# A change to a kernel

A Trainium2 kernel in raw Bass. Each change is traced through the code before it is run; then its result is given, and at the end why.

## The inputs

From the reference program:

~~~python
D_MODEL = 1024
BATCH = 1
SEQ = 256
DEPTH = 2
N_A_LAYERS = DEPTH // 2
N_B_LAYERS = DEPTH - N_A_LAYERS
N_DENSE = (DEPTH + 1) // 2
N_MOE = DEPTH // 2
D_RNN = D_MODEL
RNN_BLOCKS = 8
RNN_BLOCK_W = D_RNN // RNN_BLOCKS
CONV_W = 4
LRU_C = 8.0
HEAD_DIM = 64
N_Q_HEADS = D_MODEL // HEAD_DIM
N_KV_HEADS = 4
GROUP = N_Q_HEADS // N_KV_HEADS
WINDOW = 128
BLOCK = 128
ROPE_THETA = 10000.0
D_FF = 3 * D_MODEL
N_EXPERTS = 8
TOP_K = 2
D_FF_EXPERT = 7 * D_MODEL // 2
EPS = 1e-6
F32 = jnp.float32
kernel_name = "hybrid_rglru_yoco_swa_sink_moe"
~~~

The reference program's inputs, by name, type and shape:

~~~text
x: float32 [1, 256, 1024]
c: float32 [1, 1024]
positions: int32 [1, 256]
ada_w: float32 [2, 1024, 6144]
ada_b: float32 [2, 6144]
mix_norm: float32 [2, 1024]
ffn_norm: float32 [2, 1024]
a_w_in: float32 [1, 1024, 2048]
a_conv_w: float32 [1, 4, 1024]
a_conv_b: float32 [1, 1024]
a_gx_w: float32 [1, 8, 128, 128]
a_gx_b: float32 [1, 1024]
a_ga_w: float32 [1, 8, 128, 128]
a_ga_b: float32 [1, 1024]
a_lambda: float32 [1, 1024]
a_w_out: float32 [1, 1024, 1024]
kv_norm: float32 [1024]
kv_ada_w: float32 [1024, 2048]
kv_ada_b: float32 [2048]
w_kv: float32 [1024, 512]
k_norm: float32 [64]
b_w_q: float32 [1, 1024, 1024]
b_q_norm: float32 [1, 64]
b_sinks: float32 [1, 16]
b_w_o: float32 [1, 1024, 1024]
f_w_gu: float32 [1, 1024, 6144]
f_w_down: float32 [1, 3072, 1024]
m_router: float32 [1, 1024, 8]
m_w_gu: float32 [1, 8, 1024, 7168]
m_w_down: float32 [1, 8, 3584, 1024]
~~~

## The kernel

This version passes the check below. Parts that the changes do not touch are left out, as marked.

~~~python
import math
from contextlib import ExitStack
import concourse.bass as bass
from concourse import mybir
F32 = mybir.dt.float32
I32 = mybir.dt.int32
F32R = mybir.dt.float32r
BF16 = mybir.dt.bfloat16
ALU = mybir.AluOpType
ACT = mybir.ActivationFunctionType
AX = mybir.AxisListType
P = 128
D = 1024
SEQ = 256
KC = D // P
# ... lines 16 to 19 left out
HD = 64
NH = D // HD
# ... lines 22 to 24 left out
CAP = 96
# ... lines 26 to 29 left out
UC = 512
PAIRS_DENSE = D_FF // (2 * P)
TB = 32
TBLKS = CAP // TB
SW = 1024
# ... lines 35 to 38 left out
class Signal:
    def __init__(self, sem):
        self.sem, self.n = sem, 0
    def up(self, ins):
        ins.then_inc(self.sem, 1)
        self.n += 1
def build(nc, x, c, positions, inv_freq, ada_w, ada_b, mix_norm, ffn_norm, a_w_in, a_conv_w, a_conv_b,
# ... lines 46 to 48 left out
    with ctx:
        def sb(name, shape, dt=F32):
            return ctx.enter_context(nc.sbuf_tensor(name, shape, dt))
        def sem(name):
            return ctx.enter_context(nc.semaphore(name))
        ring = [sb(f"ring{i}", [P, SLOT]) for i in range(RING)]
        xT = sb("xT", [P, KC, SEQ])
        A = sb("A", [P, KC, SEQ])
        cols = sb("cols", [P, 224])
        mod = sb("mod", [P, 112])
        aff = sb("aff", [P, 40])
        gate1 = sb("gate1", [P, 32])
# ... lines 61 to 66 left out
        ones = sb("ones", [P, P])
        mean_w = sb("mean_w", [P, P])
        before = sb("before", [P, P])
# ... lines 70 to 100 left out
        psum = ctx.enter_context(nc.psum_tensor("psum", [P, 8, 512], F32))
        bank = [psum[:, i, :] for i in range(8)]
# ... lines 103 to 134 left out
        ada_acc = lambda v: (sqb if v % 4 < 2 else qw)[:, v % 2, :]
# ... lines 136 to 174 left out
        acc_full = [sem(f"acc_full{b}") for b in range(2)]
        acc_free = [sem(f"acc_free{b}") for b in range(2)]
        ada_sum = sem("ada_sum")
        ada_mm = sem("ada_mm")
        row_mm = sem("row_mm")
        row_done = sem("row_done")
        ada_done = sem("ada_done")
# ... lines 182 to 185 left out
        x_new = sem("x_new")
# ... lines 187 to 217 left out
        qkT_done = sem("qkT_done")
        sc_mm = sem("sc_mm")
        sc_evac = sem("sc_evac")
        nm_done = sem("nm_done")
        es_set = sem("es_set")
        exp_done = sem("exp_done")
        pn_done = sem("pn_done")
        pT_mm = sem("pT_mm")
# ... lines 226 to 231 stand in the diff
        cnt_ready = sem("cnt_ready")
        rt_a = sem("rt_a")
        rt_d = sem("rt_d")
# ... lines 235 to 271 left out
        def moe_part(gu, down, kind, t, h):
            side = lambda s: s[:, :].rearrange("p (k n) -> p k n", k=4)
            if kind == "d":
                src = down[SW * t + 4 * P * h:SW * t + 4 * P * (h + 1), :].rearrange("(i p) n -> p i n", p=P)
                return [(side, src)]
            if t < SUPERS - 1:
                c0 = SW * t + (FE if kind == "u" else 0)
                src = gu.rearrange("(k p) n -> p k n", p=P)[:, 4 * h:4 * h + 4, c0:c0 + SW]
                return [(side, src)]
# ... lines 281 to 283 left out
        def cols_of(w, c0):
            src = w.rearrange("(k p) n -> p k n", p=P)[:, :, c0:c0 + UC]
            return [(lambda s: s[:, 0:KC * UC].rearrange("p (k n) -> p k n", k=KC), src)]
# ... lines 287 to 296 left out
        def unit(name, parts, used_by):
            name_of[name] = len(units)
            units.append(parts)
            last_use.append(used_by)
        def task_end(T):
            return acc_full[T % 2], ACC_FULL_AT[T]
# ... lines 303 to 345 left out
        def ada_unit(v):
            w, v0 = (ada_w[0], 0) if v < 12 else (kv_ada_w, 12) if v < 16 else (ada_w[1], 16)
            unit(("ada", v), cols_of(w, (v - v0) * UC), ada_used(v))
        def in_unit(i):
            unit(("in", i), cols_of(a_w_in[0], i * UC), (xb_full if i < 2 else yb_full, 2 * (i % 2) + 2))
        def out_unit(i):
            unit(("out", i), cols_of(a_w_out[0], i * UC), (out_full, 2 * i + 2))
# ... lines 353 to 357 left out
        unit("gates", [
# ... lines 359 to 370 left out
        for t in range(PAIRS_DENSE):
            unit(("gu", t), gate_up_of(f_w_gu[0], D_FF, t), (dlo_ready, dense_steps.index((t, 3)) + 1))
            if t % 2:
                unit(("down", t // 2), down_of(f_w_down[0], t // 2), (dlo_ready, dense_steps.index((t, 5)) + 1))
            for v in ada_beside(t):
                ada_unit(v)
        unit("kv", cols_of(w_kv, 0), task_end(1))
# ... lines 378 to 387 stand in the diff
            s = (u - U0) % RING
            sofar[s] += 16 * len(units[u])
            full_at.append((s, sofar[s]))
        for n, (kind, e, t, h) in enumerate(moe_units):
            unit((kind, e, t, h), moe_part(m_w_gu[0][e], m_w_down[0][e], kind, t, h), (unit_used, n + 1))
# ... lines 393 to 395 left out
            full_at.append((s, sofar[s]))
        assert len(job_units) == UNITS and UNITS % RING == 0 and len(moe_units) == E * UNITS
        job_at, per_job = [], [0] * RING
# ... lines 399 to 414 stand in the diff
            most = eng.value_load(cnt_i[0:1, E:E + 1], min_val=0, max_val=SEQ)
            with eng.If(most > CAP):
                with eng.Fori(0, E) as e:
                    n = eng.value_load(cnt_i[0:1, bass.ds(e, 1)], min_val=0, max_val=SEQ)
                    with eng.If(n > CAP):
                        for b in range(1, NBLK):
                            j = eng.snap(reg, min_val=E, max_val=E * NBLK)
                            job(j, e, b, **how)
                            eng.reg_add(reg, reg, 1)
# ... lines 424 to 431 left out
        up_banks = psum[:, 2:4, :].rearrange("p b n -> p (b n)")
        y_banks = psum[:, 4:6, :].rearrange("p b n -> p (b n)")
        side_bank = lambda T: bank[(0, 1, 6, 7)[T]]
# ... lines 435 to 443 stand in the diff
        rows = [(pb_rows, 88, c[0]),
                (pa_rows, 0, ada_b[0]), (pa_rows, 48, kv_ada_b), (pa_rows, 64, ada_b[1]),
                (pa_rows, 112, mix_norm.rearrange("l n -> (l n)")), (pb_rows, 0, ffn_norm.rearrange("l n -> (l n)")),
# ... lines 447 to 452 left out
        def _(sp):
            sp.dma_start(xin[:, 0:NB, :], x[0].rearrange("(b p) n -> p b n", p=P)).then_inc(x_in, 16)
            for dst, r, src in rows[:ROWS_ON_SP]:
                v = src.rearrange("(r n) -> r n", n=P)
                sp.dma_start(dst[r:r + v.shape[0], :], v).then_inc(par_in, 16)
            for u, parts in enumerate(units):
# ... lines 459 to 461 left out
                for dst, src in parts:
                    sp.dma_start(dst(ring[s]), src).then_inc(ring_full[s], 16)
            sp.wait_ge(y_added, 16 * E)
            def job(j, e, blk=0):
                gu = m_w_gu[0][bass.ds(e, 1)].rearrange("o r n -> (o r) n")
                down = m_w_down[0][bass.ds(e, 1)].rearrange("o r n -> (o r) n")
                for i, (kind, _, t, h) in enumerate(job_units):
                    sp.wait_ge(unit_used, j * UNITS + (i - RING + 1))
                    for dst, src in moe_part(gu, down, kind, t, h):
                        sp.dma_start(dst(ring[i % RING]), src).then_inc(ring_full[i % RING], 16)
# ... lines 472 to 481 left out
        def _(pool):
            made = Signal(consts)
            def do(ins):
                made.up(ins)
# ... lines 486 to 488 left out
            do(nc.gpsimd.memset(ones[:, :], 1.0))
            do(nc.gpsimd.memset(mean_w[:, :], 1.0 / D))
            do(nc.gpsimd.memset(cpad[:, :, :], 0.0))
            do(nc.gpsimd.affine_select(out=ident[:, :], in_=ones[:, :], compare_op=ALU.is_equal, fill=0.0, base=0,
# ... lines 493 to 518 left out
            def scatter(e):
# ... lines 520 to 522 left out
                nc.gpsimd.indirect_dma_start(
                    out=out[0], out_offset=bass.IndirectOffsetOnAxis(ap=lst_i[:, e:e + 1], axis=0),
                    in_=y[0:CAP, :], in_offset=None, compute_op=ALU.add).then_inc(y_added, 16)
# ... lines 526 to 535 left out
        def _(act):
            step = Signal(act_step)
            def then(ins, signal=None):
                s = signal or step
                s.up(ins)
                act.wait_ge(s.sem, s.n)
# ... lines 542 to 553 left out
            def norm(q, affines, chunks=KC):
                table(ACT.Sqrt)
                for i in range(4):
                    act.wait_ge(x_new, 4 * q + i + 1)
# ... lines 558 to 592 left out
            act.dma_start(sinks[:, :], b_sinks.to_broadcast([P, NH])).then_inc(misc_in, 16)
# ... lines 594 to 651 left out
            for k in range(KC):
                act.wait_ge(fx_ready, k + 1)
                nc.scalar.activation(fh[:, k, :], A[:, k, :], ACT.Copy).then_inc(fh_ready, 1)
# ... lines 655 to 673 left out
            def squares(T):
                w = 256 if T < 2 else UC
                a = T
                act.wait_ge(acc_full[a % 2], a // 2 + 1)
                if T == 1:
                    act.wait_ge(ada_mm, 26)
# ... lines 680 to 744 left out
            def xrow_out(n):
                act.wait_ge(xrow_tp, n + 1)
                row = (y, xg)[n]
                for i in range(2):
                    ins = nc.scalar.activation(row[:, 512 * i:512 * i + 512], bank[6 + i][:, :], ACT.Copy)
                    ins.then_inc(xrow_done, 1)
# ... lines 751 to 806 left out
            def job(j, e, blk=0):
                take(0, xg_mm, j + (2 - E))
                for n, (kind, _, t, h) in enumerate(job_units):
# ... lines 810 to 815 left out
                    elif kind == "d" and t == SUPERS - 2:
# ... lines 817 to 826 left out
        def _(dve):
            step = Signal(dve_step)
            v_ = nc.vector
            def then(ins, signal=None):
                s = signal or step
                s.up(ins)
                dve.wait_ge(s.sem, s.n)
            dve.wait_ge(par_tp, 1)
            then(v_.tensor_copy(cols[:, 0:P + NB_ROWS], bank[5][:, 0:P + NB_ROWS]), Signal(cols_ready))
            xs = Signal(x_new)
            for i in range(4):
                dve.wait_ge(x_tp, i + 1)
                then(v_.tensor_copy(xT[:, 2 * i:2 * i + 2, :],
                                    bank[(0, 1, 6, 7)[i]][:, :].rearrange("p (a n) -> p a n", a=2)), xs)
            ad, mr = Signal(ada_done), Signal(mod_ready)
            def affine(a0, sc0, g0, signal=None):
                then(v_.scalar_tensor_tensor(out=aff[:, a0:a0 + 8], in0=mod[:, sc0:sc0 + 8], scalar=1.0,
                                             in1=cols[:, g0:g0 + 8], op0=ALU.add, op1=ALU.mult), signal)
            def gate(i, g0):
                then(v_.tensor_scalar(gate1[:, 8 * i:8 * i + 8], mod[:, g0:g0 + 8], 1.0, None, ALU.add))
            asum = Signal(ada_sum)
            def ada_chunks(v, lo=0, hi=KC):
                for k in range(lo, hi):
                    ada_chunk(v, k)
            def ada_chunk(v, k):
                slot, at = full_at[name_of[("ada", v)]]
                w = ring[slot][:, 0:KC * UC].rearrange("p (k n) -> p k n", k=KC)[:, k, :]
                if k == 0:
                    if v >= 4:
                        dve.wait_ge(ada_mm, v - 3)
                    dve.wait_ge(ring_full[slot], at)
                    then(v_.tensor_scalar(ada_acc(v), w, cact[:, 0:1], None, ALU.mult))
                else:
                    then(v_.scalar_tensor_tensor(out=ada_acc(v), in0=w, scalar=cact[:, k:k + 1], in1=ada_acc(v),
# ... lines 861 to 867 stand in the diff
                elif v == 5:
                    gate(0, 16)
                elif v == 9:
                    affine(8, 32, CB_FFN, mr)
                elif v == 11:
                    gate(1, 40)
                elif v == 15:
                    affine(16, 56, CB_KVN)
                elif v == 19:
                    affine(24, 72, CA_MIX + 8, mr)
                elif v == 21:
                    gate(2, 80)
                elif v == 25:
                    affine(32, 96, CB_FFN + 8, mr)
                elif v == 27:
                    gate(3, 104)
            xn, hm = Signal(xn_done), Signal(h_more)
            def norm(q):
                dve.wait_ge(rms_done, q + 1)
                then(v_.reciprocal(rstd[:, :], rms[:, :]))
                for i in range(4):
                    then(v_.tensor_tensor(A[:, 2 * i:2 * i + 2, :], xT[:, 2 * i:2 * i + 2, :],
# ... lines 890 to 894 left out
            then(v_.tensor_scalar(lru[:, 2, :], lru[:, 1, :], 1.0, None, ALU.add), ld)
            for v in range(ADA_ROWS):
                ada(v)
            then(v_.tensor_scalar(lru[:, 4, :], lru[:, 2, :], -1.0, None, ALU.add))
            then(v_.tensor_scalar(lru[:, 5, :], lru[:, 4, :], 0.0, None, ALU.is_equal))
            then(v_.tensor_tensor(lru[:, 4, :], lru[:, 4, :], lru[:, 5, :], ALU.add))
# ... lines 901 to 903 left out
            then(v_.tensor_tensor(lru[:, 4, :], lru[:, 4, :], lru[:, 5, :], ALU.add))
            then(v_.tensor_tensor(lru[:, 4, :], lru[:, 4, :], lru[:, 1, :], ALU.mult))
            then(v_.tensor_scalar(lru[:, 6, :], cols[:, CB_LAM:CB_LAM + 8], -1.0, 0.0, ALU.mult, ALU.max))
            then(v_.tensor_tensor(lru[:, 4, :], lru[:, 4, :], lru[:, 6, :], ALU.add))
            then(v_.tensor_scalar(s8, lru[:, 4, :], -LRU_C, None, ALU.mult), ld)
            ada_chunks(4)
            def angles():
# ... lines 911 to 917 left out
                for part in TWO_PI:
                    then(v_.scalar_tensor_tensor(out=ang[:, :, :], in0=turn[:, :, :], scalar=-part, in1=ang[:, :, :],
                                                 op0=ALU.mult, op1=ALU.add))
# ... lines 921 to 924 left out
            def conv(k):
                half = side_bank(k // 2)[:, SEQ * (k % 2):SEQ * (k % 2) + SEQ]
                dve.wait_ge(tap_done, 2 * (k // 2) + 2)
                for lag in (1, 2, 3):
                    w = cols[:, CB_CONVW + 8 * (3 - lag) + k:CB_CONVW + 8 * (3 - lag) + k + 1]
                    then(v_.scalar_tensor_tensor(out=C[:, k, lag:], in0=half[:, 0:SEQ - lag], scalar=w,
                                                 in1=C[:, k, lag:], op0=ALU.mult, op1=ALU.add), cv if lag == 3 else None)
# ... lines 932 to 934 left out
            def variance(k):
                dve.wait_ge(lru_a, k + 1)
                then(v_.scalar_tensor_tensor(out=Dd[:, k, :], in0=B[:, k, :], scalar=1.0, in1=Dd[:, k, :],
                                             op0=ALU.add, op1=ALU.mult), var)
            for k in range(4):
                conv(k)
            ada(4)
            ada_chunks(5)
            for k in range(4, 6):
                conv(k)
            ada_chunks(6)
            for k in range(6, KC):
                conv(k)
            ada(5)
# ... lines 949 to 952 left out
            ada_chunks(7)
# ... lines 954 to 957 left out
            ada_chunks(8, 0, 4)
            for k in range(KC):
                dve.wait_ge(lru_beta, k + 1)
                then(v_.tensor_tensor(G[:, k, :], G[:, k, :], Dd[:, k, :], ALU.mult))
# ... lines 962 to 980 stand in the diff
                                 ALU.subtract).then_inc(dlo_ready, 1)
            ada(6)
            ada_chunks(8, 4)
            ada(7)
            ada_chunks(9)
            ada(8)
            for k in range(KC):
                dve.wait_ge(out_full, k // 2 + 1)
                then(v_.scalar_tensor_tensor(out=xT[:, k, :], in0=out_half(k), scalar=gate1[:, k:k + 1],
                                             in1=xT[:, k, :], op0=ALU.mult, op1=ALU.add), xs if k % 2 else None)
                if k == 1:
                    ada(9)
# ... lines 993 to 998 left out
            def normed(i):
                then(v_.tensor_tensor(A[:, 2 * i:2 * i + 2, :], xT[:, 2 * i:2 * i + 2, :],
                                      rstd[:, None, :].to_broadcast([P, 2, SEQ]), ALU.mult), xn)
            normed(0)
            for i in range(4):
                for k in (2 * i, 2 * i + 1):
                    v_.tensor_scalar(A[:, k, :], A[:, k, :], aff[:, 8 + k:9 + k], mod[:, 24 + k:25 + k],
                                     ALU.mult, ALU.add).then_inc(fx_ready, 1)
                if i < 3:
                    normed(i + 1)
                for k in (2 * i, 2 * i + 1):
                    dve.wait_ge(fh_ready, k + 1)
                    v_.tensor_tensor(fl[:, k, :], A[:, k, :], fh[:, k, :].bitcast(F32), ALU.subtract).then_inc(fl_ready, 1)
            for n, (t, part) in enumerate(dense_steps):
# ... lines 1013 to 1017 left out
                if (part == 0 and t) or (m == PAIRS_DENSE - 1 and part == 4):
                    for i in range(2):
                        dve.wait_ge(silu_done, 2 * m + i + 1)
                        ins = v_.tensor_tensor(silu[:, i, :], silu[:, i, :], bank[i][:, SEQ:2 * SEQ], ALU.mult)
                    ins.then_inc(hid_done, 1)
# ... lines 1023 to 1026 left out
                if part == 3 and t:
                    for v in ada_summed_by(t - 1):
                        ada(v)
# ... lines 1030 to 1051 left out
            def qk(T):
# ... lines 1053 to 1069 left out
                ins = v_.tensor_tensor(q_, ps, cs, ALU.mult)
                ins.then_inc(acc_free[a % 2], 1)
                dve.wait_ge(acc_free[a % 2], ACC_FREE_AT[a])
# ... lines 1073 to 1081 left out
            ada_chunks(25)
            for T in range(4):
                qk(T)
                if T == 1:
                    ada(25)
            sce, nms, ess, pns, oe = (Signal(sc_evac), Signal(nm_done), Signal(es_set), Signal(pn_done),
                                      Signal(o_evac))
            def scores(p):
# ... lines 1090 to 1093 left out
                for j in range(2):
                    h = 2 * p + j
                    for c0, c1, i in ((0, P, 0), (P, 3 * P, 1)):
                        ins = v_.tensor_tensor_reduce(out=Pb[p % 3][:, j, c0:c1], in0=score_bank(j)[:, c0:c1],
                                                      in1=mask[:, c0:c1], scale=HD ** -0.5, scalar=sinks[:, h:h + 1],
                                                      op0=ALU.add, op1=ALU.max, accum_out=mx[:, h, i:i + 1])
                then(ins, sce)
                then(v_.tensor_scalar(nm[:, pair, :], mx[:, pair, :], -1.0, None, ALU.mult), nms)
                then(v_.tensor_tensor(es[:, pair, :], nm[:, pair, :], sinks[:, pair][:, :, None].to_broadcast([P, 2, 2]),
                                      ALU.add), ess)
            def probs(p):
                pair = slice(2 * p, 2 * p + 2)
                dve.wait_ge(exp_done, p + 1)
                then(v_.tensor_tensor(sm[:, pair, :], sm[:, pair, :], es[:, pair, :], ALU.add))
                then(v_.reciprocal(sm[:, pair, :], sm[:, pair, :]))
                for c0, c1, i in ((0, P, 0), (P, 3 * P, 1)):
                    ins = v_.tensor_tensor(Pb[p % 3][:, :, c0:c1], Pb[p % 3][:, :, c0:c1],
                                           sm[:, pair, i:i + 1].to_broadcast([P, 2, c1 - c0]), ALU.mult)
                then(ins, pns)
            def copy_o(p):
                dve.wait_ge(pv_mm, p + 1)
                then(v_.tensor_copy(A[:, p, :], heads_bank[:, 0:SEQ]), oe)
# ... lines 1116 to 1118 left out
            for p in range(NH // 2):
# ... lines 1120 to 1122 left out
                if p + 2 < NH // 2:
                    scores(p + 2)
                if p == 0:
                    qk(5)
# ... lines 1127 to 1139 stand in the diff
            idx = iota[:, None, 0:E].to_broadcast([P, NB, E])
            bc = lambda i: rts[:, i, :][:, :, None].to_broadcast([P, NB, E])
            dve.wait_ge(rt_mm, 1)
            then(v_.tensor_copy(R(0), bank[5][:, 0:NB * E].rearrange("p (b e) -> p b e", b=NB)))
            for r in range(2):
# ... lines 1145 to 1147 left out
                then(v_.scalar_tensor_tensor(out=R(1), in0=R(1), scalar=-64.0, in1=idx, op0=ALU.mult, op1=ALU.add))
                then(v_.tensor_reduce(col(2), R(1), AX.X, ALU.min))
                then(v_.tensor_tensor(oh, R(1), bc(2), ALU.is_equal))
                if r == 0:
                    then(v_.scalar_tensor_tensor(out=R(3), in0=oh, scalar=-3e38, in1=lg, op0=ALU.mult, op1=ALU.add))
            then(v_.tensor_tensor(msk, R(2), R(5), ALU.add), Signal(mask_ready))
# ... lines 1154 to 1156 left out
            def counts_and_gates():
# ... lines 1158 to 1162 left out
                then(v_.tensor_scalar(col(5), col(4), 1.0, None, ALU.add))
# ... lines 1164 to 1167 left out
                then(v_.tensor_tensor(gates, R(6), R(7), ALU.add))
            def select(g, e, blk):
                after(dve, xg_mm, g)
                for n in range(NB):
                    ins = v_.tensor_scalar(sel[:, n, :], iota[:, blk * CAP:(blk + 1) * CAP],
                                           rt[:, 10, n, bass.ds(e, 1)], rt[:, 11, n, bass.ds(e, 1)],
                                           ALU.is_equal, ALU.mult)
                ins.then_inc(sel_ready, 1)
# ... lines 1176 to 1189 left out
            def ranks():
                of = lambda i: rank[:, i, :, :]
                many = rank[:, 2, 0, None, :].to_broadcast([P, NB, E])
                then(v_.scalar_tensor_tensor(out=of(0), in0=pos, scalar=-2.0, in1=many, op0=ALU.mult, op1=ALU.add))
                then(v_.tensor_tensor(of(0), of(0), tg[:, :, :, 0], ALU.add))
                then(v_.tensor_scalar(of(1), msk, -1.0, 1.0, ALU.mult, ALU.add))
                then(v_.tensor_tensor(of(0), of(0), of(1), ALU.mult))
                then(v_.tensor_copy(tg[:, :, :, 1], gates))
                then(v_.tensor_tensor(of(0), of(0), pos, ALU.add), Signal(rank_ready))
# ... lines 1199 to 1207 left out
                dve.wait_ge(y_moved, TBLKS * (e + 1))
                v_.scalar_tensor_tensor(out=y[0:CAP, 768:1024], in0=y[0:CAP, 768:1024], scalar=lst[:, e:e + 1],
                                        in1=g2row[0:CAP, 768:1024], op0=ALU.mult, op1=ALU.mult).then_inc(y_ready, 1)
# ... lines 1211 to 1219 stand in the diff
                    lists_out()
                elif kind == "d" and t == SUPERS - 1:
                    y_scale(e)
            def job(j, e, blk=0):
                select(j + (1 - E), e, blk)
                for b in range(NB):
                    ins = v_.tensor_scalar(selg[:, b, :], iota[:, blk * CAP:(blk + 1) * CAP],
                                           rt[:, 10, b, bass.ds(e, 1)], rt[:, 9, b, bass.ds(e, 1)],
                                           ALU.is_equal, ALU.mult)
                ins.then_inc(selg_ready, 1)
                for n, (kind, _, t, h) in enumerate(job_units):
                    if kind == "u" and h == 1:
                        product(j * SUPERS + t, j * UNITS + (n + 1))
                    elif kind == "g" and (t, h) == (SUPERS - 1, 1):
                        product_tail(j * SUPERS + t, j * TBLKS + TBLKS)
                for n in range(NB):
                    dve.wait_ge(orow_in, j * 32 + (16 * (n + 1) - 32 * E))
                    for i in range(2):
# ... lines 1238 to 1241 left out
                        v_.tensor_tensor(orow[:, half], orow[:, half], back, ALU.add).then_inc(orow_done, 1)
                        dve.wait_ge(orow_done, j * 4 + (2 * n + i + 1 - 4 * E))
                dve.wait_ge(orow_out, j * 32 + (32 - 32 * E))
            def then_x(ins, at):
                ins.then_inc(orow_mul, 1)
# ... lines 1247 to 1249 left out
        def _(pe):
            mm = nc.tensor.matmul
            def transposed(dst, src, i=ident):
                return nc.tensor.transpose(dst, src, i)
            half_ones = ones[:, :].bitcast(BF16)[:, None, :].to_broadcast([P, 2, 2 * P])
            def keep_clock(b, times):
                for _ in range(times):
                    mm(b, ident[:, :].bitcast(BF16)[:, 0:P], half_ones, start=True, stop=True)
            pe.wait_ge(consts, CONSTS)
            keep_clock(bank[2][:, :], 5)
# ... lines 1260 to 1273 left out
            def columns(name):
                return arrived(name)[:, 0:KC * UC].rearrange("p (k n) -> p k n", k=KC)
            tasks = [0]
            def acc_bank():
                T = tasks[0]
                tasks[0] += 1
                if T >= 2:
                    wait_free(pe, T - 2)
                return T, bank[T % 2]
            def stats(q, pairs=range(4)):
                for i in pairs:
                    pe.wait_ge(sq_done, 4 * q + i + 1)
                    for k in (2 * i, 2 * i + 1):
                        last = mm(stat_bank(q)[:, 0:SEQ], mean_w[:, :], B[:, k, :], start=k == 0, stop=k == KC - 1)
                if k == KC - 1:
                    last.then_inc(stat_mm, 1)
            def ada_as_row(v):
                w = columns(("ada", v))
                for k in range(KC):
                    j = 32 * (k % 4)
                    last = mm(row_bank(v)[j:j + 32, :], cpad[:, k, :], w[:, k, :], start=k < 4, stop=k >= 4)
                last.then_inc(row_mm, 1)
            def ada(v):
                if v >= 2:
                    pe.wait_ge(ada_done, v - 1)
                if v < ADA_ROWS:
                    pe.wait_ge(row_done, v + 1)
# ... lines 1301 to 1320 stand in the diff
            keep_clock(bank[5][:, :], 4)
            ada(0)
            ada_as_row(1)
            keep_clock(bank[5][:, :], 4)
            ada(1)
            keep_clock(bank[5][:, :], 4)
            pe.wait_ge(row_done, 1)
            ada_as_row(2)
            keep_clock(bank[5][:, :], 4)
            ada(2)
            keep_clock(bank[5][:, :], 4)
            pe.wait_ge(row_done, 2)
            ada_as_row(3)
            keep_clock(bank[5][:, :], 3)
            ada(3)
            keep_clock(bank[5][:, :], 4)
            def in_products(T, k, a, **how):
                w = columns(("in", T // 2))
                i = 2 * (T % 2) + a
                return mm(side_bank(T % 4)[:, SEQ * a:SEQ * a + SEQ], w[:, k, i * P:(i + 1) * P], H[:, k, :], **how)
            def mix_in(T):
# ... lines 1342 to 1345 left out
                else:
                    for k in range(KC):
                        pe.wait_ge(h_done, k + 1)
                        for a in range(2):
                            last = in_products(T, k, a, start=k == 0 and a == 0, stop=k == KC - 1, skip_group_check=True)
# ... lines 1351 to 1358 left out
            def gates(k):
# ... lines 1360 to 1363 left out
                mm(gate_bank(k)[:, 0:SEQ], w[:, k * P:(k + 1) * P], C[:, k, :], start=True, stop=True)
                mm(gate_bank(k)[:, SEQ:2 * SEQ], w[:, 1024 + k * P:1024 + (k + 1) * P], C[:, k, :], start=True,
                   stop=True).then_inc(gate_full, 1)
            def mix_out(a, k):
                w = columns(("out", a // 4))
                i = a % 4
                return mm(out_half(a), w[:, k, i * P:(i + 1) * P], C[:, k, :], start=k == 0 and a % 2 == 0,
# ... lines 1371 to 1444 left out
            for n in range(NB):
                T, b = acc_bank()
                for k in range(KC):
                    if n == 0:
                        pe.wait_ge(h_done, 8 + k + 1)
                    last = mm(b[:, :], H[:, k, n * P:(n + 1) * P], w_kv_[:, k, :], start=k == 0, stop=k == KC - 1)
                last.then_inc(acc_full[T % 2], 1)
            def to_T(T):
                pe.wait_ge(rope_done, T + 1)
                if T:
                    pe.wait_ge(qkT_done, T)
                for i in range(4):
                    src = (kdup[:, T, :, :, :].rearrange("p h t d -> p (h t d)") if T < 2 else qw[:, T % 2, :])
                    last = transposed(turned_bank[:, i * P:(i + 1) * P], src[:, i * P:(i + 1) * P], ident[:, :])
                last.then_inc(qk_tp, 1)
            ada(25)
            pe.wait_ge(h_done, 24)
            def q_products(T, ks):
                w, n = columns(("q", T // 2 - 1)), T % 2
                for k in ks:
                    last = mm(bank[T % 2][:, :], C[:, k, n * P:(n + 1) * P], w[:, k, :], start=k == 0, stop=k == KC - 1)
                if k == KC - 1:
                    last.then_inc(acc_full[T % 2], 1)
            def scores(p):
                if p:
                    pe.wait_ge(sc_evac, p)
                pe.wait_ge(qkT_done, 4 if p < NH // 4 else 6)
                g = 2 * p // (NH // NKV)
                for j in range(2):
                    lo = HD * j
                    mm(score_bank(j)[:, 0:P], B[lo:lo + HD, p, 0:P], kT[lo:lo + HD, g, 0:P], start=True, stop=True)
                for j in range(2):
                    lo = HD * j
                    last = mm(score_bank(j)[:, P:3 * P], B[lo:lo + HD, p, P:2 * P], kT[lo:lo + HD, g, :], start=True,
# ... lines 1479 to 1489 left out
            def values(p):
                pe.wait_ge(pT_evac, p + 1)
                if p:
                    pe.wait_ge(o_evac, p)
                g = 2 * p // (NH // NKV)
                v0, v1 = vt[:, 0, g * HD:(g + 1) * HD], vt[:, 1, g * HD:(g + 1) * HD]
                for j in range(2):
                    o = heads_bank[HD * j:HD * j + HD, :]
                    p_ = PT[:, 2 * (p % 2) + j, :]
                    mm(o[:, 0:P], v0, p_[:, 0:P], start=True, stop=True)
# ... lines 1500 to 1505 stand in the diff
                to_T(T - 2)
            acc_bank()
            q_products(4, range(6))
# ... lines 1509 to 1511 left out
            acc_bank()
# ... lines 1513 to 1519 left out
            for p in range(NH // 2):
                if p + 2 < NH // 2:
                    scores(p + 2)
                if p:
# ... lines 1524 to 1539 stand in the diff
                    pe.wait_ge(h_done, 24 + k + 1)
                else:
                    pe.wait_ge(h_more, k - KC // 2 + 1)
                for n in range(NB):
# ... lines 1544 to 1551 stand in the diff
                                      H[:, 4 * (i % 2) + a, (i // 2) * P:(i // 2 + 1) * P], ident[:, :])
                last.then_inc(ht_tp, 1)
            pe.wait_ge(mask_ready, 1)
            mm(bank[4][:, 0:E], before[:, :], msk[:, 0, :], start=True, stop=True)
            mm(bank[4][:, E:2 * E], before[:, :], msk[:, 1, :], start=True, stop=False)
            mm(bank[4][:, E:2 * E], ones[:, :], msk[:, 0, :], start=False, stop=True)
            mm(bank[4][:, 2 * E:3 * E], ones[:, :], msk[:, 0, :], start=True, stop=False)
            mm(bank[4][:, 2 * E:3 * E], ones[:, :], msk[:, 1, :], start=False, stop=True).then_inc(pos_mm, 1)
            keep_clock(bank[2][:, :], 6)
            pe.wait_ge(ht_done, 4)
            def gather(g):
                pe.wait_ge(sel_ready, g + 1)
                for k in range(KC):
                    for n in range(NB):
                        last = mm(bank[6 + k // 4][:, (k % 4) * CAP:(k % 4 + 1) * CAP],
# ... lines 1567 to 1575 left out
            def x_rows(n):
                pe.wait_ge(hT_ready, n + 1)
                for k in range(KC):
                    last = transposed(bank[6 + k // 4][:, (k % 4) * P:(k % 4 + 1) * P],
                                      xT[:, k, n * P:(n + 1) * P], ident[:, :])
                last.then_inc(xrow_tp, 1)
            def g2_rows():
                pe.wait_ge(xrow_done, 2 * NB)
                for k in range(KC):
                    last = mm(bank[6 + k // 4][:, (k % 4) * P:(k % 4 + 1) * P],
                              gate1[:, 24 + k:25 + k].to_broadcast([P, P]), ident[:, :], start=True, stop=True)
                last.then_inc(g2_mm, 1)
            def lists():
                pe.wait_ge(pick_ready, NB * E)
                pe.wait_ge(xrow_done, 2)
                for e in range(E):
                    for n in range(NB):
                        last = mm(bank[7][0:CAP, 2 * e:2 * e + 2], pick[:, n, e, :], tg[:, n, e, :],
                                  start=n == 0, stop=n == NB - 1)
                last.then_inc(lists_mm, 1)
            def rounds(banks, block, w, first, last):
                for c0, n in ((0, 512), (512, 256)):
                    for j in range(TBLKS):
                        mm(banks[TB * j:TB * j + TB, c0:c0 + n], block(j, j), w[:, c0:c0 + n], start=first, stop=last,
                           skip_group_check=True)
                    for r in range(c0 // 256, (c0 + n) // 256):
                        ins = mm(banks[TB * TBLKS:, 256 * r:256 * r + 256], block(TBLKS, r), w[:, 768:1024],
                                 start=first and r % 2 == 0, stop=last, skip_group_check=True)
                return ins
# ... lines 1605 to 1629 left out
            for n, (kind, e, t, h) in enumerate(moe_units):
# ... lines 1631 to 1636 left out
                elif kind == "u" and h == 0:
                    after(pe, hs_ready, q)
                elif kind == "d" and h == 0:
# ... lines 1640 to 1645 stand in the diff
                pe.wait_ge(ring_full[slot], at)
                for i in range(4):
                    if kind == "g" and t == 0 and i == 0:
                        pe.wait_ge(xe_ready, 2 * e + 1 + h)
# ... lines 1650 to 1656 left out
                    if kind == "g" and h == 0 and q:
                        if t == 0:
                            pe.wait_ge(xe_ready, 2 * e + 2)
                        elif q == 2:
                            pe.wait_ge(lists_ready, 1)
                        elif q == 3:
                            pe.wait_ge(g2_done, 2)
                        hidden_T((t - 1) % SUPERS, q - 1)
                    elif kind == "d" and (e, t, h) == (E - 1, SUPERS - 2, 0):
# ... lines 1666 to 1671 stand in the diff
                        g2_rows()
                    elif kind == "d" and (t, h) == (SUPERS - 2, 0) and e + 1 < E:
                        turn_rows(e + 1)
            def job(j, e, blk=0):
                gather(j + (1 - E))
                for n, (kind, _, t, h) in enumerate(job_units):
# ... lines 1678 to 1683 left out
                    elif kind == "u" and h == 0:
                        pe.wait_ge(hs_ready, j * SUPERS + t)
                    elif kind == "d" and h == 0:
# ... lines 1687 to 1690 left out
                    for i in range(4):
# ... lines 1692 to 1700 left out
                        elif kind == "d" and (t, h) == (SUPERS - 2, 0):
# ... lines 1702 to 1709 left out
                for n in range(NB):
                    for i in range(2):
                        mm(bank[(2, 3, 6, 7)[2 * n + i]][:, :], selT[:, n * P:(n + 1) * P],
# ... lines 1713 to 1715 left out
NAMES = ["x", "c", "positions", "inv_freq", "ada_w", "ada_b", "mix_norm", "ffn_norm", "a_w_in", "a_conv_w", "a_conv_b",
         "a_gx_w", "a_gx_b", "a_ga_w", "a_ga_b", "a_lambda", "a_w_out", "kv_norm", "kv_ada_w", "kv_ada_b", "w_kv",
         "k_norm", "b_w_q", "b_q_norm", "b_sinks", "b_w_o", "f_w_gu", "f_w_down", "m_router", "m_w_gu", "m_w_down"]
# ... lines 1719 to 1733 left out
~~~

## The check

Each version is built for the chip and then run in the instruction-level simulator with its race detector on. The run must end, and the outputs must be finite and agree with the reference within bounds. A version can fail by a data race, a semaphore race, a deadlock, NaN or inf, wrong values, a read of memory that it has not written, or a refusal by the build. The simulator fills memory that was never written with NaN and refuses most reads of bytes that still belong to an earlier tile.

## Change 1, to the kernel above

~~~diff
--- before.py
+++ after.py
@@ -226,6 +226,7 @@
         pT_evac = sem("pT_evac")
         pv_mm = sem("pv_mm")
         o_evac = sem("o_evac")
+        o_full = sem("o_full")
         rt_mm = sem("rt_mm")
         mask_ready = sem("mask_ready")
         pos_mm = sem("pos_mm")
@@ -378,10 +379,10 @@
         ada_unit(25)
         for i in range(2):
             unit(("q", i), cols_of(b_w_q[0], i * UC), task_end(3 + 2 * i))
+        for i in range(2):
+            unit(("o", i), cols_of(b_w_o[0], i * UC), (o_full, 2 * i + 2))
         for v in (26, 27):
             ada_unit(v)
-        for i in range(2):
-            unit(("o", i), cols_of(b_w_o[0], i * UC), task_end(7 + 2 * i))
         U0 = len(units)
         full_at, sofar = [], [0] * RING
         for u in range(U0):
@@ -399,16 +400,13 @@
         for i, (kind, _, t, h) in enumerate(job_units):
             per_job[i % RING] += 16 * (2 if (kind, t) == ("g", SUPERS - 1) else 1)
             job_at.append(per_job[i % RING])
-        acc_tasks = 10
+        acc_tasks = 6
         ACC_FREE_AT = {T: T // 2 + 1 for T in range(6)}
         def after(eng, sem, v):
             if not isinstance(v, int) or v > 0:
                 eng.wait_ge(sem, v)
         def wait_free(eng, T):
-            if T >= 6:
-                eng.wait_ge(x_new, 12 + T - 6 + 1)
-            else:
-                eng.wait_ge(acc_free[T % 2], ACC_FREE_AT[T])
+            eng.wait_ge(acc_free[T % 2], ACC_FREE_AT[T])
         def more_jobs(eng, job, **how):
             reg = eng.alloc_register(f"job_{eng.engine.name}")
             eng.reg_mov(reg, E)
@@ -435,9 +433,11 @@
         gate_bank = lambda k: bank[(4, 5)[k % 2]]
         out_half = lambda a: bank[(4, 5, 0, 1)[a // 2]][:, SEQ * (a % 2):SEQ * (a % 2) + SEQ]
         stat_bank = lambda q: bank[6 if q == 1 else 4]
+        ada_bank = lambda v: bank[2 + v % 2] if v < 26 else bank[5][:, 4 * (v - 26):4 * (v - 26) + 4]
         row_bank = lambda v: bank[6 + v % 2]
         score_bank = lambda j: bank[2 + j]
         rows_bank = lambda i: bank[(6, 7, 0, 1)[i]]
+        o_half = lambda a: bank[(0, 1, 7, 2)[a // 2]][:, SEQ * (a % 2):SEQ * (a % 2) + SEQ]
         heads_bank = bank[6]
         turned_bank = bank[7]
         CONSTS = 15
@@ -861,7 +861,7 @@
                                                  op0=ALU.mult, op1=ALU.add), asum if k == KC - 1 else None)
             def ada(v):
                 dve.wait_ge(ada_mm, v + 1)
-                then(v_.tensor_tensor(mod[:, 4 * v:4 * v + 4], bank[2 + v % 2][:, 0:4], cols[:, 4 * v:4 * v + 4],
+                then(v_.tensor_tensor(mod[:, 4 * v:4 * v + 4], ada_bank(v)[:, 0:4], cols[:, 4 * v:4 * v + 4],
                                       ALU.add), ad)
                 if v == 3:
                     affine(0, 8, CA_MIX, mr)
@@ -962,19 +962,11 @@
                 then(v_.tensor_tensor_scan(C[:, k, :], A[:, k, :], G[:, k, :], 0.0, ALU.mult, ALU.add))
                 dve.wait_ge(yb_free, k // 2 + 1)
                 then(v_.tensor_tensor(C[:, k, :], C[:, k, :], B[:, k, :], ALU.mult), mxd)
-            def residual(T0, g, between=lambda i: None):
-                for T in range(T0, T0 + 4):
-                    between(T - T0)
-                    dve.wait_ge(acc_full[T % 2], T // 2 + 1)
-                    for a in range(2):
-                        k = 2 * (T - T0) + a
-                        ins = v_.scalar_tensor_tensor(out=xT[:, k, :], in0=bank[T % 2][:, SEQ * a:SEQ * a + SEQ],
-                                                      scalar=gate1[:, 8 * g + k:8 * g + k + 1], in1=xT[:, k, :],
-                                                      op0=ALU.mult, op1=ALU.add)
-                        if a == 0:
-                            then(ins)
-                        else:
-                            then(ins, xs)
+            def residual_o():
+                for k in range(KC):
+                    dve.wait_ge(o_full, k // 2 + 1)
+                    then(v_.scalar_tensor_tensor(out=xT[:, k, :], in0=o_half(k), scalar=gate1[:, 16 + k:17 + k],
+                                                 in1=xT[:, k, :], op0=ALU.mult, op1=ALU.add), xs if k % 2 else None)
             def dense_lo(n):
                 dve.wait_ge(dhi_ready, n + 1)
                 v_.tensor_tensor(dlo[:, n % WB, :], dense_raw(*dense_steps[n]), dhi[:, n % WB, :].bitcast(F32),
@@ -1127,13 +1119,11 @@
             for p in (NH // 2 - 2, NH // 2 - 1):
                 copy_o(p)
             dve.wait_ge(qk_tp, 6)
-            residual(6, 2, lambda i: ada_chunks(26 + i) if i < 2 else None)
+            residual_o()
             norm(3)
             for k in range(KC // 2, KC):
                 then(v_.tensor_scalar(H[:, k, :], A[:, k, :], aff[:, 32 + k:33 + k], mod[:, 88 + k:89 + k],
                                       ALU.mult, ALU.add), hm)
-            for v in (26, 27):
-                ada(v)
             R = lambda i: rt[:, i, :, 0:E]
             then(v_.memset(rt[:, 9:12, :, E:E + 1], 0.0))
             col = lambda i: rts[:, i, :]
@@ -1211,9 +1201,14 @@
             select(0, 0, 0)
             counts_and_gates()
             ranks()
+            for v in (26, 27):
+                ada_chunks(v)
             for n, (kind, e, t, h) in enumerate(moe_units):
                 if kind == "u" and h == 1:
                     product(SUPERS * e + t, n + 1)
+                    if n == 3:
+                        for v in (26, 27):
+                            ada(v)
                 elif kind == "g" and (t, h) == (SUPERS - 1, 1):
                     product_tail(SUPERS * e + t, TBLKS * (e + 1))
                 elif kind == "d" and (e, t, h) == (0, 0, 0):
@@ -1301,20 +1296,9 @@
                 else:
                     pe.wait_ge(ada_sum, ada_sum_at(v))
                 for i in range(UC // P):
-                    last = mm(bank[2 + v % 2][:, i:i + 1], ada_acc(v)[:, i * P:(i + 1) * P], ones[:, 0:1],
+                    last = mm(ada_bank(v)[:, i:i + 1], ada_acc(v)[:, i * P:(i + 1) * P], ones[:, 0:1],
                               start=True, stop=True)
                 last.then_inc(ada_mm, 1)
-            def project(name, src, after_tile):
-                w = columns(name)
-                for tk in range(2):
-                    T, b = acc_bank()
-                    for a in range(2):
-                        i = 2 * tk + a
-                        for k in range(KC):
-                            last = mm(b[:, SEQ * a:SEQ * a + SEQ], w[:, k, i * P:(i + 1) * P], src[:, k, :],
-                                      start=k == 0, stop=k == KC - 1)
-                    last.then_inc(acc_full[T % 2], 1)
-                    after_tile(tk)
             stats(0)
             pe.wait_ge(cact_ready, 2)
             ada_as_row(0)
@@ -1500,6 +1484,14 @@
                     mm(o[:, P:2 * P], v0, p_[:, P:2 * P], start=True, stop=False)
                     last = mm(o[:, P:2 * P], v1, p_[:, 2 * P:3 * P], start=False, stop=True)
                 last.then_inc(pv_mm, 1)
+            def o_products(k, blocks):
+                pe.wait_ge(o_evac, k + 1)
+                for a in blocks:
+                    w = columns(("o", a // 4))
+                    last = mm(o_half(a), w[:, k, (a % 4) * P:(a % 4 + 1) * P], A[:, k, :],
+                              start=k == 0 and a % 2 == 0, stop=k == KC - 1, skip_group_check=True)
+                    if k == KC - 1 and a % 2:
+                        last.then_inc(o_full, 1)
             for T in range(2, 4):
                 acc_bank()
                 q_products(T, range(KC))
@@ -1524,16 +1516,22 @@
                     values(p - 1)
                 if p == 1:
                     to_T(5)
-                keep_clock(bank[0][:, :], 2)
+                if p == 2:
+                    wait_free(pe, 5)
+                    pe.wait_ge(qkT_done, 6)
+                if p < 2:
+                    keep_clock(bank[0][:, :], 2)
+                else:
+                    o_products(p - 2, range(6))
                 probs_T(p)
+            assert tasks[0] == acc_tasks
             values(NH // 2 - 1)
-            pe.wait_ge(o_evac, KC)
-            for i in range(2):
-                project(("o", i), A, after_tile=lambda tk, i=i: stats(3, [2 * i + tk - 1]) if i or tk else None)
-            assert tasks[0] == acc_tasks
-            stats(3, [3])
-            for v in (26, 27):
-                ada(v)
+            pe.wait_ge(sc_evac, NH // 2)
+            for k in range(6):
+                o_products(k, (6, 7))
+            o_products(6, range(8))
+            o_products(7, range(8))
+            stats(3)
             keep_clock(bank[0][:, :], 7)
             for k in range(KC):
                 if k < KC // 2:
@@ -1544,8 +1542,7 @@
                     last = mm(bank[5][:, n * E:(n + 1) * E], H[:, k, n * P:(n + 1) * P], rt_w[:, k, :],
                               start=k == 0 and n == 0, stop=k == KC - 1, skip_group_check=True)
             last.then_inc(rt_mm, 1)
-            for T in (acc_tasks - 2, acc_tasks - 1):
-                wait_free(pe, T)
+            pe.wait_ge(x_new, 16)
             for i in range(4):
                 for a in range(4):
                     last = transposed(rows_bank(i)[:, a * P:(a + 1) * P],
@@ -1640,6 +1637,7 @@
                     pe.wait_ge(hT_ready, q + 1)
                     if q == 0:
                         pe.wait_ge(cnt_ready, 1)
+                        pe.wait_ge(ada_done, 28)
                     elif t == 0:
                         pe.wait_ge(y_ready, 2 * e)
                 slot, at = full_at[U0 + n]
@@ -1666,6 +1664,9 @@
                         hidden_T(SUPERS - 1, q + 1)
                     elif kind == "u" and h == 0 and e == 0 and 1 <= t <= NB:
                         x_rows(t - 1)
+                    elif n == 3:
+                        for v in (26, 27):
+                            ada(v)
                     elif kind == "d" and (e, t, h) == (0, 0, 0):
                         lists()
                     elif kind == "d" and (e, t, h) == (0, 1, 0):
~~~

### Trace

1. The diff in order.
- New semaphore `o_full`.
- Units `("o", 0/1)` move ahead of ada 26 and 27, and their last use becomes `(o_full, 2 * i + 2)`.
- `acc_tasks` goes from 10 to 6, and `wait_free` loses its `x_new` branch.
- New `ada_bank` puts v = 26, 27 in bank 5, columns 0:4 and 4:8. New `o_half` uses banks 0, 1, 7, 2.
- DVE: `residual` becomes `residual_o`. ada chunks 26 and 27 move after `ranks()`, and `ada(26)`, `ada(27)` move to MoE unit n == 3.
- PE: `project` is removed and `o_products` is interleaved with attention. `stats(3)` runs whole, and a single `x_new` 16 wait replaces two `wait_free` calls.
- PE in MoE: `ada_done` 28 before the first "d", and `ada(26)`, `ada(27)` in a branch at n == 3.

2. Task counts. `acc_bank()` is called for two kv tiles, T = 2 and 3, then twice more: 6 in all, so `assert tasks[0] == acc_tasks` holds. `ACC_FREE_AT` covers 0..5, and the removed branch served only T >= 6.

3. Does interleaved accumulation keep its partial sums? For k = 0: a = 0 has start true in bank 0 columns 0:256 and clears the bank's bits. a = 1 has start false in columns 256:512, where the bits are clear, so it overwrites. At k = 1 both add. The Trainium skill's PSUM page states this: `first_mm` clears the whole bank's bits, and a matmul without it overwrites where a bit is clear. No later start falls in banks 0, 1 or 7 while their groups are open, because `keep_clock(bank[0])` runs only for p < 2 and again after `stats(3)`. Bank 2 starts after the loop with k = 0..5 for blocks 6 and 7, then k = 6 and 7 over all blocks. Every block gets k = 0..7 once.

4. Are those banks free in time?
- Banks 0 and 1 held q tasks 4 and 5. At p == 2, `wait_free(pe, 5)` waits `acc_free[1]` >= 3. Bank 0 was already written by `keep_clock` at p = 0 in the old code, behind lines left out, and the task 5 release is issued by a later DVE call.
- Bank 7 is `turned_bank`, last written by `to_T(5)` at p == 1; `pe.wait_ge(qkT_done, 6)` covers its evacuation.
- Bank 2 is a score bank. `pe.wait_ge(sc_evac, NH // 2)` means 8 evacuations, the last pair included.
- The bank of `probs_T` is not printed; banks 4 and 5 are what the printed names leave free.

5. Can `o_evac` deadlock? At p = 2, PE has issued `values(1)`, which waits `o_evac` 1, and `o_products(0)` waits `o_evac` 1 too. At p = 7, `o_products(5)` waits 6, which `values(6)` has already waited for. After the loop `values(7)` waits 7, k = 6 waits 7 and k = 7 waits 8, with `values(7)` issued beforehand. DVE's final `copy_o` calls precede `residual_o`. No cycle.

6. `o_full`: at k = 7 odd blocks increment, giving 1..4. DVE waits `k // 2 + 1`, with `o_half(k)` in bank 0, 1, 7, 2 in that order. DVE reads bank 0 while PE writes bank 1, so the banks differ. Unit o0 is released at 2, after block 3's last k; o1 at 4. The skill's TensorE page has matmuls completing in program order, so weight reads end first. `xs` rises four times, 13..16, as before.

7. Buffers around norm 3. ACT squares into B only after `x_new` 13, which follows `o_full` 1, after all score reads of B and after block 0 and 1's reads of A. A is rewritten by `norm(3)` after `rms_done`, behind all sixteen. `keep_clock(bank[0])` follows `stats(3)`, hence `x_new` 16. `rows_bank` banks 6, 7, 0 and 1 are covered by `x_new` 16 and `o_evac` 8.

8. Ring order. ada 26 and 27 are U0-2 and U0-1, slots RING-2 and RING-1. MoE units RING-2 and RING-1 need their release. DVE runs the chunks before its MoE loop, needing only `ring_full` and `ada_mm` 23 and 24, long met. `ada_used` is left out; a release by sum or by `ada_mm` would leave no cycle if RING exceeds 5. RING itself is not printed.

9. `ada_acc(26)`, `ada_acc(27)` are `qw[:, 0, :]`, `qw[:, 1, :]`. The last transposes of `qw` are covered by `dve.wait_ge(qk_tp, 6)`. Any alias of `qw` in the MoE phase would lie in left-out lines; none is printed.

10. Bank 5 in MoE. Router logits there are read by DVE before `mask_ready`, which PE waits for. `ada(26)` on PE waits `ada_done` 25, `ada(27)` waits 26, both met. First "d" into `y_banks` waits 28, so both reads finish before bank 5 is overwritten.

11. Can PE write columns 4:8 of `ada(27)` while DVE reads columns 0:4 of `ada(26)`? The `ada_done` wait of 26 covers only v = 25, so it does not order this pair, and the skill's PSUM page makes a shared bank a collision even on disjoint columns. On DVE, however, `product(SUPERS * e + t, n + 1)` precedes `ada(26)`. Its second argument, 4, is the count that `unit_used` reaches at the end of unit 3. The new PE branch sits inside `for i in range(4)`. If it runs before that unit's last matmul, both ada groups finish before DVE passes `product`. If it runs at i = 3, DVE still has product work first, while PE has eight one-column matmuls. The guard line is left out, so this stays an exposure, not a proven overlap.

12. `n == 3`: units 0..3 end with "u", h = 1, t = 0. Earlier branches test "g", "d", or "u" with h == 0, so the new branch is reached, matching DVE's place.

13. `gate(3, 104)` now comes late: does `g2_rows()` read it in time? `ada_done` 28 rises before `gate(3)`. But `g2_rows` sits at d (0, 1, 0), behind `hT_ready` 2, which needs the hidden product of t = 1. DVE issues that after `gate(3)`, whose `then` waits for completion. Ordered.

14. Weighing: accumulation, bank handovers, ring release and late gate close. The riskiest new access is DVE's bank 5 read beside PE's second ada group; `product(SUPERS * e + t, n + 1)` ahead of it on DVE is the line that most likely closes it. The left-out guard and aliases of `qw` remain. The forecast is a pass, with a bank conflict the likeliest failure.

Verdict before the run: it passes the check (chance of passing: 69 in 100).

### Result

The version failed with a data race.

~~~text
PsumBankConflict: PSUM bank conflict (core 0): DVE READ(psum) and the earlier PE WRITE(psum) both use PSUM bank 5, partitions 0-31, and nothing orders them: the earlier instruction is PE instruction #2676 and engine DVE is only synchronized with PE instructions through #2672.
Prior Instruction I-7358 :  PE Matmult out=[dt.float32@psum_set+2567:[[4096, 128], [1, 1]]] in=[dt.float32@ones_set:[[128, 128], [1, 1]], dt.float32@qw_set+896:[[1024, 128], [1, 128]]] start_tensor_calc=True stop_tensor_calc=True tile_size=(128, 128) tile_position=(0, 0)  update:S[ada_mm]++1
Current Instruction I-3695 : DVE TensorTensor wait:S[ada_mm]>=27 out=[dt.float32@mod_set+104:[[112, 128], [1, 4]]] in=[dt.float32@psum_set+2560:[[4096, 128], [1, 4]], dt.float32@cols_set+104:[[224, 128], [1, 4]]] op=AluOpType.add  update:S[ada_done]++1
~~~

## Trying a fix

Step 11 found this pair: PE #2676 is the last matmul of `ada(27)`, at bank 5 column 7; DVE reads columns 0:4 behind `ada_mm` >= 27, ordered only through #2672. DVE must wait for `ada_mm` 28 before reading; PE needs only `ada_done` 26.

~~~diff
--- before.py
+++ after.py
@@ -1208,4 +1208,5 @@
                     product(SUPERS * e + t, n + 1)
                     if n == 3:
+                        dve.wait_ge(ada_mm, 28)
                         for v in (26, 27):
                             ada(v)
~~~

Count 28 comes from the last matmul of `ada(27)`, so both DVE reads of bank 5 follow every write of the two groups. No cycle arises: PE's `ada(27)` needs `ada_done` 26, set by v = 25, and sums made before the MoE loop. The first down product already waits for `ada_done` 28. The remaining risk is a second fault hidden behind this one, likely an alias of `qw` or a late read of bank 5 in left-out lines. Chance of passing: 83 in 100.

The patched version passed the check.

The pass confirms that waiting for `ada_mm` 28 orders both reads of bank 5; it was not run on a chip. It cures the fault and gives up only DVE's addition for v = 26 beside PE's second group. "DVE must wait" is too strong: PE could wait for `ada_done` 27 before `ada(27)`. "PE needs only `ada_done` 26" omits `ada_sum`. The risk named in left-out lines was a guess.

## Why change 1 failed

The rule that decides is on the Trainium skill's PSUM page and is what the check enforces: two engines that access one bank and 32-partition quadrant at the same time collide, even at disjoint columns, so something must order them. Before the change, `bank[2 + v % 2]` kept the two groups in banks 2 and 3, so the same waits were harmless.

A chip is at risk too: by the same page an overlap raises `PSUM_COLLISION` and can return wrong data.

The trace in hindsight. Step 11 asked the right question, then called its finding "an exposure, not a proven overlap". Neither of its two escapes held. The first needed the branch to run before unit 3's last matmul, which rests on a left-out guard; the run shows that DVE's wait in `product` did not cover the second group. The second, "DVE still has product work first", is an argument about duration, which orders nothing.

The check asks whether anything orders the accesses, not whether they overlap in time. The wait printed at the read itself was one count short of the second group's end.

Step 14 repeated the error: it named the `product` line as the one "that most likely closes it" and forecast a pass with the hazard still open. Step 10 holds for the later `y_banks` write but says nothing of the pair inside bank 5. The patched version puts the missing order at the read and relies on no guard.

To carry over. When a change moves two producer and consumer groups from alternating PSUM banks into one bank, check that the first group's read is ordered after the second group's last write, or the second group's first write after that read. Disjoint columns do not order them, nor does the time that earlier work on the reading engine takes; a wait in that work does so only if it covers the second group's last write.
